# A change to a kernel

A Trainium2 kernel in raw Bass. Each change is traced through the code before it is run; then its result is given, and at the end why.

## The inputs

From the reference program:

~~~python
D_MODEL = 1024
BATCH = 1
SEQ = 512
DEPTH = 2
N_MIXERS = 2
N_A_LAYERS = (DEPTH + 1) // 2
N_B_LAYERS = DEPTH // 2
RMS_EPS = 1e-6
LRU_WIDTH = D_MODEL
LRU_HEADS = 4
LRU_BLOCK = LRU_WIDTH // LRU_HEADS
CONV_WIDTH = 4
LRU_C = 8.0
RWKV_HEAD = 64
RWKV_HEADS = D_MODEL // RWKV_HEAD
DECAY_LORA = 64
AAA_LORA = 64
GATE_LORA = 128
RWKV_GN_EPS = 64e-5
MEM_LEN = 256
MEM_HEADS = 4
MEM_HEAD_DIM = D_MODEL // MEM_HEADS
D_FF = 4 * D_MODEL
DEPTH_2 = 1
N_MEM = 256
EPS = 1e-6
HEAD_DIM = 64
DIL_PATTERNS = ((128, 1), (512, 4), (2048, 16))
N_GROUPS = len(DIL_PATTERNS)
ATTN_SLOTS = 4
ATTN_HEADS = N_GROUPS * ATTN_SLOTS
ATTN_WIDTH = ATTN_HEADS * HEAD_DIM
ATTN_OUT = ATTN_SLOTS * HEAD_DIM
ROT_DIM = HEAD_DIM // 4
ROPE_THETA = 500000.0
CONV_WIDTH_2 = 768
CONV_K = 3
MEM_HEAD_DIM_2 = 128
MEM_WIDTH = MEM_HEADS * MEM_HEAD_DIM_2
N_BRANCH = 3
IN_COLS = sum(IN_SIZES)
IN_SPLITS = tuple(int(c) for c in np.cumsum(IN_SIZES)[:-1])
N_EXPERT_GROUPS = 4
EXPERTS_PER_GROUP = 8
def setup_inputs(seed=0):
    out = dict(first_inputs(seed))
    for name, value in second_inputs(seed + 1).items():
        if name != "x":
            out[name + "_2"] = value
    return out
def setup_inputs(seed=0):
    import zlib
    import numpy as np
    out = dict(_drawn_inputs(seed))
    spreads = {}
    factors = {'a_gate_b': 7.372,
     'b_w1': 8.0,
     'b_w2': 8.0,
     'b_gn_b': 8.0,
     'g_mem_2': 8.0,
     'g_qn_attn_2': 8.0,
     'g_kn_attn_2': 8.0,
     'g_qn_mem_2': 8.0,
     'g_kn_mem_2': 8.0,
     'b_router_group_2': 33.897,
     'b_router_expert_2': 42.78,
     'g_ffn_2': 5.077}
    for name, (base, spread) in spreads.items():
        noise = np.random.default_rng([zlib.crc32(name.encode()), seed]).standard_normal(out[name].shape)
        drawn = base * np.exp(spread * noise) if base else spread * noise
        out[name] = __import__('jax').numpy.asarray(drawn.astype(out[name].dtype))
    for name, factor in factors.items():
        out[name] = (out[name] * factor).astype(out[name].dtype)
    return out
~~~

## The kernel

This version passes the check below. Parts that the changes do not touch are left out, as marked.

~~~python
from contextlib import ExitStack
import numpy as np
import concourse.bass as bass
from concourse import mybir
F32 = mybir.dt.float32
I32 = mybir.dt.int32
F32R = mybir.dt.float32r
U32 = mybir.dt.uint32
ALU = mybir.AluOpType
ACT = mybir.ActivationFunctionType
AX_X = mybir.AxisListType.X
P = 128
D = 1024
T = 512
DT = D // P
TT = T // P
# ... lines 17 to 19 left out
EPS = 1e-6
# ... lines 21 to 23 left out
HD = 64
CH = 32
GN_EPS = 64e-5
DECAY = float(np.exp(np.float32(-0.5)))
BIG = 1e30
# ... lines 29 to 31 left out
CAP = 64
# ... lines 33 to 38 left out
def param_columns():
    cols, at = {}, 0
    for name, n in [
        ("ln", 2 * 6 * 8), ("mem_norm", 8), ("conv_w", 32), ("conv_b", 8), ("b_in", 16),
        ("gate_b", 16), ("lam", 8), ("b_out", 8), ("mu", 48), ("w0", 8), ("a0", 8), ("k_k", 8),
# ... lines 44 to 47 left out
        at += n
    return cols, at
PCOL, NPAR = param_columns()
def const_columns():
    cols, width = {}, {}
    for region, name, n in [
# ... lines 54 to 60 stand in the diff
        cols[name] = (region, width.get(region, 0), n)
        width[region] = width.get(region, 0) + n
    return cols, width
CCOL, CWIDTH = const_columns()
def constants():
    c = {r: np.zeros((P, w), np.float32) for r, w in CWIDTH.items()}
    def put(name, a):
        region, at, n = CCOL[name]
        c[region][:, at:at + n] = a
    i = np.arange(P)
    put("ident", np.eye(P))
    put("ones", 1.0)
    put("blk", (i[:, None] // HD == i[None] // HD))
    put("reset", (np.arange(T) % CH != 0)[None].repeat(P, 0))
# ... lines 75 to 77 left out
    put("gmask", np.concatenate([strict, incl, strict, incl], 1))
    rot = np.zeros((P, P))
    for h in (0, HD):
        for d in range(8):
            rot[h + 8 + d, h + d] = -1.0
            rot[h + d, h + 8 + d] = 1.0
    put("rot", rot)
    d = i % HD
    inv = np.float32(500000.0) ** (-np.arange(0, 16, 2, dtype=np.float32) / np.float32(16))
    put("inv", np.where(d < 16, inv[d % 8], 0.0)[:, None])
# ... lines 88 to 99 stand in the diff
    put("beyond", (NE - 1.0 - np.arange(32))[None].repeat(P, 0))
    put("row", i[:, None])
    put("place", i[None].repeat(P, 0))
    return c
class Lin:
    def __init__(self, name, src, cols, k=D, kind="chan", evac="act", w=None, rows=TT,
# ... lines 106 to 113 left out
        self.after = after
        self.chunks, self.tiles = [], 0
        for c0 in range(0, cols, w):
            ww = min(w, cols - c0)
            for kg in range(self.kt // kc):
                self.chunks.append((kg, c0, ww))
            self.tiles += -(-ww // P) if kind == "chan" else rows
        self.rows = rows
    def dram(self, kg, c0, w):
        v = self.src.rearrange("(kt p) n -> p kt n", p=self.kp)
        return v[:, kg * self.kc:(kg + 1) * self.kc, c0:c0 + w]
# ... lines 125 to 160 left out
def program(nc, a, out, phases, known):
    ctx = ExitStack()
    with ctx:
# ... lines 164 to 170 left out
        def mark(name, key, by=1):
            s = sem(name)
            given[GROUP.get(name, name)] += by
            assert (name, key) not in marked, (name, key)
            marked[name, key] = given[GROUP.get(name, name)]
            return s, by
        def at(name, key):
            if known is None:
                return sem(name), 1
            v = known[name, key]
            return at(*v) if isinstance(v, tuple) else (sem(name), v)
        def sb(name, shape, dt=F32):
            return ctx.enter_context(nc.sbuf_tensor(name, shape, dt))
        def both(name, shape, pieces=1):
# ... lines 185 to 189 left out
        X = sb("X", [P, DT, T])
        H, HP = both("H", [P, DT, T + 4])
        Wr, WP = both("Wr", [P, 4, SLOT])
        A, AP = both("A", [P, 7 * 8, T], 7)
# ... lines 194 to 208 left out
        small = sb("small", [P, 256])
        eps_sb = sb("eps_sb", [P, 8])
        BK = ctx.enter_context(nc.psum_tensor("product_banks", [P, 4, T], F32))
# ... lines 212 to 218 left out
        S2 = ctx.enter_context(nc.psum_tensor("score_banks", [P, 2, T], F32))
        B6 = ctx.enter_context(nc.psum_tensor("turn_bank", [P, T], F32))
        B7 = ctx.enter_context(nc.psum_tensor("stat_bank", [P, T], F32))
        flat = Wr.rearrange("p r n -> p (r n)")
        def tile(n, k=None):
            return A[:, n, :] if k is None else A[:, n:n + k, :]
# ... lines 225 to 227 left out
        def cc(name, a0=0, n=None):
            r, first, m = CCOL[name]
            return con[r][:, first + a0:first + a0 + (m if n is None else n)]
# ... lines 231 to 233 left out
        def hn(k):
            return H[:, k, 4:]
# ... lines 236 to 247 left out
        def memory_plan(i, tag, after=None):
# ... lines 249 to 313 left out
        def last_use(L, n):
# ... lines 315 to 318 left out
            kg, c0, ww = L.chunks[n]
            t = -(-(c0 + ww) // P) - 1
            return (L.name, t) if kg == L.kt // L.kc - 1 else (L.name, t, kg)
        NU_, SIDE = 4 * TT, 3
        split_uses, split_from, run_of, split0, chunk_uses, run = [], [], [], {}, [], 0
        for L in plan:
            run += bool(L.chunks) and not L.split
            split0[L.name] = len(split_uses)
            for n in range(len(L.chunks)):
# ... lines 328 to 330 left out
                kg, c0, ww = L.chunks[n]
                for j in range(ww // P):
                    t = c0 // P + j
# ... lines 334 to 337 left out
        parts_slot, slot_before, region_free, last_in = [], [], {}, {}
        for s in range(len(split_uses)):
            two = split_uses[s][0] in ("r", "k_", "v_")
            order_ = [i for i in range(2 if two else 3)]
            i = min(order_, key=lambda i: last_in.get(i, -1))
# ... lines 343 to 349 stand in the diff
        def weight_parts(s):
            if parts_slot[s] == 2:
                v = third_parts.rearrange("p a (k n) -> p a k n", k=8)
            else:
                v = WP[:, 2 + parts_slot[s], :].rearrange("p (a k n) -> p a k n", a=2, k=8)
# ... lines 355 to 360 left out
        def weights_high(act, upto):
            for s in range(highs[0], min(upto + 1, len(split_uses))):
# ... lines 363 to 368 left out
                nc.scalar.activation(weight_parts(s)[0], loaded_part(s), ACT.Copy).then_inc(
# ... lines 370 to 378 left out
        def split_weights(pool, name, tiles_=None):
# ... lines 380 to 382 left out
            for s in range(lows[0], upto):
                hi, lo = weight_parts(s)
                pool.wait_ge(*at("weights_high", s))
                nc.gpsimd.tensor_tensor(lo, loaded_part(s), hi, ALU.subtract).then_inc(
                    *mark("weights_split", s))
            lows[0] = max(lows[0], upto)
        def high_part(act, key, dst, src, ready, **kw):
            for r in ready:
                act.wait_ge(*at(*r))
            nc.scalar.activation(dst, src, ACT.Copy, **kw).then_inc(*mark("high_part_ready", key))
        def low_part(dve, key, dst, src, hi):
            dve.wait_ge(*at("high_part_ready", key))
            nc.vector.tensor_tensor(dst, src, hi, ALU.subtract).then_inc(
# ... lines 396 to 421 left out
        def product(pe, name, rhs, ready, width=T, then=lambda t: None, **kw):
# ... lines 423 to 426 left out
            for n, (kg, c0, ww) in enumerate(L.chunks):
                w = slot_of(pe, name, n, L.kc, ww)
                for j in range(-(-ww // P)):
                    t, m = c0 // P + j, min(P, ww - j * P)
                    bank = bank_for(pe, name, t) if kg == 0 else psum_of(name, t)
# ... lines 432 to 441 left out
        def split_product(pe, L, rhs, ready, then, early=None):
# ... lines 443 to 447 left out
            for kg, c0, ww in L.chunks:
                for j in range(ww // P):
# ... lines 450 to 453 left out
                    hi, lo = weight_parts(s)
                    pe.wait_ge(*at("weights_split", s))
                    bank = bank_for(pe, L.name, t) if kg == 0 else psum_of(L.name, t)
# ... lines 457 to 470 left out
        def side_by_side(pe, L, rhs, n, square):
# ... lines 472 to 474 left out
            for k in range(L.kt):
                x_hi, x_lo = rhs(k)
                for t in range(SIDE):
# ... lines 478 to 481 left out
                    hi, lo = weights[t]
# ... lines 483 to 496 left out
        def take_product(act, name, t, ahead=True):
            if not by_name[name].split:
                return await_product(act, name, t)
            s = split_uses.index((name, t))
            weights_high(act, s)
            weights_ahead(act, s - 1)
            act.wait_ge(*at("products_done", (name, t)))
            if ahead:
                weights_ahead(act, s)
            return psum_of(name, t)
        def weights_after(act, name, t):
            weights_ahead(act, split_uses.index((name, t)))
        def product_rows(pe, name, lhs, ready, then=lambda t: None):
            L = by_name[name]
            for n, (kg, c0, ww) in enumerate(L.chunks):
                w = slot_of(pe, name, n, L.kc, ww)
                for m in range(L.rows):
                    bank = bank_for(pe, name, n * L.rows + m)
                    for k in range(L.kc):
                        for r in ready(k):
                            pe.wait_ge(*at(*r))
                        mm = pe.matmul(bank[:, 0:ww], lhs(k, m), w[:, k, :],
                                       start=(k == 0), stop=(k == L.kc - 1))
                    mm.then_inc(*mark("products_done", (name, n * L.rows + m)))
                    then(n * L.rows + m)
# ... lines 522 to 576 left out
        def branch_add(dve, n, t):
# ... lines 578 to 580 left out
            nc.vector.tensor_tensor(ACC, S2[:, t % 2, :], ACC, ALU.add).then_inc(
                *mark("squares_added", (n, t)))
        def branch_sum(pe, n):
# ... lines 584 to 587 left out
            pe.matmul(B7[:, :], ones, SQ[:, 1, :], start=False, stop=True).then_inc(
# ... lines 589 to 640 left out
        def arena(first):
            return lambda t: A[:, first + t, :]
        chain = [0]
        def link(dve, ins):
            chain[0] += 1
            ins.then_inc(sem("vector_step"), 1)
            dve.wait_ge(sem("vector_step"), chain[0])
        achain = [0]
        def alink(act, ins):
            achain[0] += 1
            ins.then_inc(sem("scalar_step"), 1)
# ... lines 652 to 658 left out
        def lru_act(act):
# ... lines 660 to 666 left out
            def projected(name, i):
                act.wait_ge(*at("products_read_by_dve", (name, i)))
                out_ = tile(i + 8 * (name == "w_u"))
# ... lines 670 to 692 left out
            for j in range(8):
                if j >= 2:
                    act.wait_ge(*at("gain_squared_ready", j - 2))
                nc.scalar.activation(TMP[:, j % 2, :], tile(24 + j), ACT.Exp,
                                     scale=small[:, j:j + 1])
                alink(act, nc.scalar.activation(tile(40 + j), tile(24 + j), ACT.Tanh,
                                                scale=small[:, 16 + j:17 + j]))
                nc.scalar.activation(tile(24 + j), tile(24 + j), ACT.Exp,
                                     scale=small[:, 16 + j:17 + j]).then_inc(
                    *mark("decay_ready", j))
            for j in range(8):
                act.wait_ge(*at("gain_squared_ready", j))
                nc.scalar.activation(tile(40 + j), tile(40 + j), ACT.Sqrt, scale=-1.0).then_inc(
# ... lines 706 to 713 left out
            for j in range(8):
                ps = take_product(act, "w_out", j, ahead=(j < 7))
                branch_square(act, "l0o", j, ps[:, :], bias=pc("b_out", j))
                nc.scalar.activation(tile(24 + j), ps[:, :], ACT.Identity, scale=gain(0, 1)(j),
                                     bias=small[:, 24 + j:25 + j]).then_inc(
# ... lines 719 to 721 left out
        def gates_pe(pe):
            for g in range(2):
# ... lines 724 to 726 left out
                for h in range(4):
                    for j in range(2):
                        t = g * 8 + h * 2 + j
                        bank = bank_for(pe, "gates", t)
# ... lines 731 to 743 left out
        def lru_dve(dve):
# ... lines 745 to 754 left out
            def convolved(j):
# ... lines 756 to 759 left out
                for s in (1, 2, 3):
                    ins = nc.vector.scalar_tensor_tensor(
# ... lines 762 to 765 left out
                    else:
                        ins.then_inc(*mark("conv_ready", j))
# ... lines 768 to 777 left out
            for j in range(8):
                dve.wait_ge(*at("products_read_by_act", ("gates", 8 + j)))
# ... lines 780 to 825 left out
        def take_key(act, tag, j):
            ps = take_product(act, tag + "k", j)
            nc.scalar.activation(key_tile(tag, j), ps[:, 0:M], ACT.Copy).then_inc(
                *mark("products_read_by_act", (tag + "k", j)))
        def take_value(act, tag, j):
            ps = take_product(act, tag + "v", j)
            nc.scalar.activation(value_rows(tag, j % 2, (j // 2) * 256, 256), ps[:, 0:256],
                                 ACT.Copy).then_inc(*mark("products_read_by_act", (tag + "v", j)))
        def attend_act(act, i, tag, prev, scale, heads, dt, g_in, g_out, own_mem):
# ... lines 835 to 847 left out
            for j in range(8):
                ps = take_product(act, tag + "o", j, ahead=(j < 7))
                branch_square(act, tag + "x", j, ps[:, :])
                nc.scalar.activation(tile(40 + j), ps[:, :], ACT.Copy, scale=gain(i, 3)(j)).then_inc(
# ... lines 852 to 859 left out
        def softmax_act(act, tag, h, scale):
# ... lines 861 to 863 left out
            for q in range(TT):
                nc.scalar.activation(probs(h)[:, q, :], scores[:, q, :], ACT.Exp,
                                     bias=small[:, 32 + 4 * (h % 2) + q:33 + 4 * (h % 2) + q],
                                     scale=scale,
                                     accum_out=small[:, 40 + 4 * (h % 2) + q:41 + 4 * (h % 2) + q]).then_inc(
                    *mark("probs_ready", (tag, h, q)))
        def turned_act(act, tag, h, dt):
            for m in range(MT):
# ... lines 872 to 874 left out
                nc.scalar.activation(turned(h, m), (B6 if m == 0 else B7)[:, :], ACT.Copy).then_inc(
                    *mark("turned_ready", (tag, h, m)))
            for d in range(dt):
# ... lines 878 to 883 left out
                nc.scalar.activation(tile(24 + j), psum_of(tag + "ov", j)[:, :], ACT.Copy).then_inc(
# ... lines 885 to 911 left out
        def mix_pe(pe, tag, h, dt):
            pe.wait_ge(*at("probs_normed", (tag, h)))
            pe.wait_ge(*at("products_read_by_act", (tag + "v", by_name[tag + "v"].tiles - 1)))
# ... lines 915 to 921 left out
            for d in range(dt):
                j = h * dt + d
                bank = bank_for(pe, tag + "ov", j)
# ... lines 925 to 929 left out
        def softmax_dve(dve, tag, h, scale):
# ... lines 931 to 937 left out
            for q in range(TT):
                ins = nc.vector.tensor_scalar(probs(h)[:, q, :], probs(h)[:, q, :],
                                              small[:, d0 + q:d0 + q + 1], None, ALU.mult)
            ins.then_inc(*mark("probs_normed", (tag, h)))
# ... lines 942 to 965 left out
        HNORM = [(half[:, 108 + j, :], M, "ones", P, pc("knm")) for j in range(4)] + \
# ... lines 967 to 971 left out
        def hnorm_act(act, lo, hi, between):
            def square(i):
                src, w = HNORM[i][0], HNORM[i][1]
                act.wait_ge(*at("products_read_by_act", HREADY[i]))
# ... lines 976 to 982 left out
            for i in range(lo, hi):
# ... lines 984 to 988 left out
                if i >= lo + 2:
                    act.wait_ge(*at("head_normed", i - 2))
                elif lo == 0:
                    act.wait_ge(*at("residual_free", 0))
                nc.scalar.activation(TMP[:, i % 2, 0:w], (B6, B7)[i % 2][:, 0:w], ACT.Sqrt,
                                     scale=1.0 / HNORM[i][3], bias=eps_col(EPS)).then_inc(
                    *mark("head_root", i))
        def hnorm_pe(pe, lo, first, last):
            for i in range(lo + first, lo + last + 1):
                pe.wait_ge(*at("head_square", i))
                if i >= lo + 2:
                    pe.wait_ge(*at("head_root", i - 2))
                elif lo == 0:
# ... lines 1002 to 1005 left out
                pe.matmul((B6, B7)[i % 2][:, 0:w], cc(HNORM[i][2]), SQ[:, i % 2, 0:w],
                          start=True, stop=True).then_inc(*mark("head_summed", i))
        def hnorm_dve(dve, lo, hi):
            for i in range(lo, hi):
                src, w, _, _, g = HNORM[i]
                dve.wait_ge(*at("head_root", i))
                s = TMP[:, i % 2, 0:w]
# ... lines 1013 to 1024 stand in the diff
            for c in (ROPE_C1, ROPE_C2, ROPE_C3):
                link(dve, nc.vector.scalar_tensor_tensor(out=ang, in0=k, scalar=-c, in1=ang,
                                                         op0=ALU.mult, op1=ALU.add))
            nc.vector.tensor_scalar(tile(19), ang, 3.1415925, -3.1415925, ALU.min, ALU.max).then_inc(
                *mark("angle_ready", 0))
# ... lines 1030 to 1032 left out
        def angles_act(act):
            act.wait_ge(*at("angle_ready", 0))
            nc.scalar.activation(tile(18), tile(19), ACT.Sin, scale=0.5).then_inc(
                *mark("half_sine_ready", 0))
            nc.scalar.activation(tile(19), tile(19), ACT.Sin).then_inc(*mark("sine_ready", 0))
        def rope_pe(pe):
            for i in range(12):
# ... lines 1040 to 1043 left out
                pe.matmul((B6, B7)[i % 2][:, :], cc("rot"), tile(i), start=True, stop=True).then_inc(
                    *mark("rotated", i))
        def rope_dve(dve):
            dve.wait_ge(*at("sine_ready", 0))
            dve.wait_ge(*at("head_normed", 19))
            for i in range(12):
                dve.wait_ge(*at("rotated", i))
                nc.vector.tensor_tensor(TMP[:, i % 2, :], (B6, B7)[i % 2][:, :], tile(19),
                                        ALU.mult).then_inc(*mark("rotated_read", i))
                link(dve, nc.vector.tensor_tensor(tile(i), tile(i), tile(18), ALU.mult))
                nc.vector.tensor_tensor(tile(i), tile(i), TMP[:, i % 2, :], ALU.add).then_inc(
# ... lines 1055 to 1171 stand in the diff
        def hn_parts2(k):
            return HP[:, k, 4:], LOW2[k]
        def gate_tile(b, j):
            return tile((34, 0, 8)[b] + j)
        def second_act(act, prev):
# ... lines 1177 to 1179 left out
                take_key(act, "c", j)
            norm_squares(act, "cn", xt, x_ready(prev))
            for j in range(4):
                take_value(act, "c", j)
            take(act, "cq", arena(16), ACT.Copy, n=4)
# ... lines 1185 to 1194 stand in the diff
                    turned_act(act, "c", h - 1, 1)
            turned_act(act, "c", 3, 1)
            def take_va(j):
                ps = take_product(act, "va", j)
                nc.scalar.activation(VA[:, j % TT, (j // TT) * 256:(j // TT + 1) * 256],
                                     ps[:, 0:256], ACT.Copy).then_inc(
                    *mark("products_read_by_act", ("va", j)))
# ... lines 1202 to 1210 stand in the diff
                    high_part(act, ("normed", i), SCP[:, i % 2, :], hn(i),
                              [("normed_in_parts", i - 2)] if i >= 2 else [])
                if 1 <= i <= DT:
                    act.wait_ge(*at("low_part_ready", ("normed", i - 1)))
                    nc.scalar.activation(HP[:, i - 1, 4:], SCP[:, (i - 1) % 2, :], ACT.Copy).then_inc(
                        *mark("normed_in_parts", i - 1))
            act.wait_ge(*at("slot_out", NU - 1))
            for n, first in (("cx", 0), ("cc", 6), ("cb", 12)):
                take(act, n, arena(first), ACT.Copy, n=6)
            for b in range(3):
                for j in range(8):
                    ps = take_product(act, f"gate{b}", j)
                    if b:
                        act.wait_ge(*at("conv2_ready", 5))
                    nc.scalar.activation(gate_tile(b, j), ps[:, :], ACT.Sigmoid).then_inc(
                        *mark("products_read_by_act", (f"gate{b}", j)))
# ... lines 1227 to 1230 left out
            nc.scalar.activation(small[:, 252:253], eps_col(1.0), ACT.Sqrt)
            for j in range(8):
                take_product(act, "wout2", j)
                gained_act(act, j)
        def second_pe(pe):
# ... lines 1236 to 1240 left out
            product(pe, "cq", hn, lambda k: [("normed_ready", ("cn", k))])
            pe.wait_ge(*at("loaded_conC", 0))
            product(pe, "qa", hn, lambda k: [], then=lambda t: hnorm_pe(pe, 0, t, t))
            hnorm_pe(pe, 0, 6, 7)
            product(pe, "ka", hn, lambda k: [])
            for h in range(5):
                if h < 4:
# ... lines 1248 to 1261 stand in the diff
            branch = (arena(32), arena(18), arena(24))
            ready = (lambda k: [("slot_out_read", NU - 1)], lambda k: [("conv2_ready", k)],
                     lambda k: [("products_read_by_act", ("cov", k))])
            for b in range(3):
                product(pe, f"gate{b}", hn_parts2, lambda k: [])
# ... lines 1267 to 1272 left out
        def second_dve(dve):
            if "B" not in phases:
                memory_norm(dve, "c")
            norm_apply(dve, "cn", xt, hn, lambda t: pc("g_mix", t))
            nc.vector.memset(small[:, 254:255], 0.0).then_inc(*mark("residual_free", 0))
            hnorm_dve(dve, 0, 8)
            for h in range(4):
                softmax_dve(dve, "c", h, P ** -0.5)
# ... lines 1281 to 1293 stand in the diff
                u, y = tile(j), tile(18 + j)
                for n in ("cx", "cc", "cb"):
                    dve.wait_ge(*at("products_read_by_act", (n, j)))
                link(dve, nc.vector.tensor_tensor(u, u, tile(6 + j), ALU.mult))
                link(dve, nc.vector.tensor_scalar(y, u, pc("conv2", 6 + j), None, ALU.mult))
# ... lines 1299 to 1306 left out
            for b in range(3):
                for j in range(8):
                    dve.wait_ge(*at("products_read_by_act", (f"gate{b}", j)))
# ... lines 1310 to 1313 left out
                    if b:
                        dve.wait_ge(*at("products_read_by_dve", (f"proj{b}", j)))
                        ins = nc.vector.tensor_tensor(tile(42 + j), tile(42 + j), dst, ALU.add)
                        if b == 1:
                            link(dve, ins)
                        else:
                            ins.then_inc(*mark("merged", j))
# ... lines 1321 to 1347 left out
        CNT, NB, BEND, BST, JUMP = (lbf[:, 840 + 32 * i:872 + 32 * i] for i in range(5))
        BF_ = lbf[:, 1004:1004 + NX]
        TMPB = tmf[:, 0:7 * NE].rearrange("p (c n) -> p c n", c=7)
# ... lines 1351 to 1370 left out
        DSUMS = [lbf[:, 1000:1004], lbf[:, 1004 + NX:1008 + NX]]
        FIRST = SQ[:, 0, :].rearrange("p (m r) -> p m r", m=TT)
        def square_of_row(t):
            return LW if t == 0 else SQ[:, 1, :] if t == DT - 1 else (B6, B7)[t % 2][:, :]
        def gained_act(act, t):
            act.wait_ge(*at("products_read_by_dve", ("wout2", t)))
            nc.scalar.activation(hn(t), X[:, t, :], ACT.Copy, scale=pc("g_ffn", t)).then_inc(
# ... lines 1378 to 1401 left out
        def route_dve(dve):
# ... lines 1403 to 1409 left out
            for m in range(TT):
                ins = nc.vector.scalar_tensor_tensor(
# ... lines 1412 to 1441 left out
            for c in range(7):
                ins = nc.vector.tensor_scalar(TMPB[:, c, :], CNT, float(CAP * (c + 1)), None,
# ... lines 1444 to 1461 left out
            nc.vector.memset(small[:, 253:254], 0.0).then_inc(*mark("rows_known", 0))
            for m in range(TT):
                ins = nc.vector.tensor_scalar(FIRST[:, m, :], cc("place"), DSUMS[0][:, m:m + 1], None,
                                              ALU.is_equal)
            link(dve, ins)
            for m in range(TT):
                ins = nc.vector.scalar_tensor_tensor(
                    out=FIRST[:, m, :], in0=cc("place"), scalar=DSUMS[1][:, m:m + 1],
                    in1=FIRST[:, m, :], op0=ALU.is_equal, op1=ALU.add)
            ins.then_inc(*mark("first_places_ready", 0))
# ... lines 1472 to 1483 left out
        def route_act(act):
# ... lines 1485 to 1498 left out
            nc.scalar.activation(EXG, SHG, ACT.Exp).then_inc(*mark("group_exp_ready", 0))
            act.wait_ge(*at("margin_ready", 0))
            nc.scalar.activation(EX, DM, ACT.Exp).then_inc(*mark("margin_exp_ready", 0))
# ... lines 1502 to 1686 left out
        def pair_rows_act(act, b):
# ... lines 1688 to 1690 left out
            for g in range(2):
                nc.scalar.activation(XT[b % 2][:, g * T:(g + 1) * T], (B6, B7)[g][:, :],
                                     ACT.Copy).then_inc(*mark("pair_rows_ready", (b, g)))
            if 0 < b < len(PAIRS) - 2:
                load_rows(act, b + 2)
        def pair_silu_act(act, b):
# ... lines 1697 to 1701 left out
            nc.scalar.activation(HROW[b % 2][:, :], BK[:, 0, :], ACT.Silu).then_inc(
                *mark("silu_ready", b))
        def hidden_turn_act(act, b):
# ... lines 1705 to 1707 left out
            nc.scalar.activation(HT[b % 2], S2[:, 0, :], ACT.Copy).then_inc(
                *mark("hidden_turned_ready", b))
        def pair_out_act(act, b):
# ... lines 1711 to 1713 left out
            for n in range(2):
                nc.scalar.activation(YR[b % 2][:, n * T:(n + 1) * T], BK[:, 2 + n, :],
                                     ACT.Copy).then_inc(*mark("pair_output_ready", (b, n)))
# ... lines 1717 to 1732 left out
        def experts_dve(dve):
            for b in range(len(PAIRS)):
                dve.wait_ge(*at("silu_ready", b))
                dve.wait_ge(*at("unit_used", ("up", b)))
                nc.vector.tensor_tensor(HROW[b % 2], BK[:, 1, :], HROW[b % 2], ALU.mult).then_inc(
# ... lines 1738 to 1752 left out
        def combine_dve(dve):
            for m in range(TT):
                for k in range(2):
                    dve.wait_ge(*at(f"gathered{4 * k + m}", 0))
                    dve.wait_ge(*at("rows_ready", ("xr", 3, 1)))
                    ins = nc.vector.scalar_tensor_tensor(
# ... lines 1759 to 1762 left out
                    else:
                        ins.then_inc(*mark("token_done", m))
# ... lines 1765 to 1773 left out
        def mlp_act(act, i, tag, prev):
            early_parts_act(act, tag + "n", gain(i, 4), x_ready(prev), arena(40))
            for h in range(2):
# ... lines 1777 to 1796 left out
                if h == 0:
                    for j in range(8):
                        ps = take_product(act, tag + "down0", j)
                        nc.scalar.activation(tile(32 + j), ps[:, :], ACT.Copy).then_inc(
                            *mark("products_read_by_act", (tag + "down0", j)))
                else:
                    for j in range(8):
# ... lines 1804 to 1806 left out
                        nc.scalar.activation(tile(32 + j), tile(32 + j), ACT.Copy,
                                             scale=gain(i, 5)(j)).then_inc(
# ... lines 1809 to 1821 left out
        def mlp_dve(dve, i, tag):
# ... lines 1823 to 1838 left out
            for j in range(8):
                ps = await_product(dve, tag + "down1", j)
                dve.wait_ge(*at("products_read_by_act", (tag + "down0", j)))
# ... lines 1842 to 1870 left out
        MIX_PARTS = {0: parts(16, 48), 2: parts(16, 48),
# ... lines 1872 to 1876 left out
        def mix_act(act, m):
            i, name = MIX[m]
            for t in range(8):
# ... lines 1880 to 1883 left out
                nc.scalar.activation(mixbuf(m, t), hn(t), ACT.Copy,
                                     scale=comp[:, i * 8 + t:i * 8 + t + 1]).then_inc(
# ... lines 1886 to 1897 left out
        def take(act, name, dst, func, bias=None, n=8, rows=P):
            for j in range(n):
                ps = take_product(act, name, j)
                kw = {} if bias is None else {"bias": pc(bias, j)}
                nc.scalar.activation(dst(j), ps[0:rows, :], func, **kw).then_inc(
                    *mark("products_read_by_act", (name, j)))
        def rwkv_act(act, prev):
# ... lines 1905 to 1930 left out
            for j in range(8):
# ... lines 1932 to 1934 left out
                nc.scalar.activation(tile(16 + j), ps[:, :], ACT.Copy).then_inc(
# ... lines 1936 to 1939 left out
                nc.scalar.activation(TMP[:, j % 2, :], (B6, B7)[j % 2][:, :], ACT.Sqrt).then_inc(
                    *mark("kk_root", j))
            for j in range(8):
# ... lines 1943 to 1946 left out
                nc.scalar.activation(tile(24 + j), tile(24 + j), ACT.Exp, scale=-DECAY).then_inc(
                    *mark("decays_ready", (j, 0)))
                nc.scalar.activation(TMP[:, j % 2, :], tile(40 + j), ACT.Exp, scale=DECAY).then_inc(
                    *mark("decays_ready", (j, 1)))
                nc.scalar.activation(tile(40 + j), tile(40 + j), ACT.Exp, scale=-DECAY).then_inc(
                    *mark("decays_ready", (j, 2)))
                act.wait_ge(*at("decays_ready", (j, 2)))
                nc.scalar.activation(Pc[:, j, :], tile(40 + j)[:, CH - 1:T:CH], ACT.Copy).then_inc(
                    *mark("chunk_decay_ready", j))
            for m in range(TT):
                for g in range(2):
# ... lines 1958 to 1960 left out
                    nc.scalar.activation(VR[:, m, g * 512:(g + 1) * 512],
                                         (B6, B7)[g][:, :], ACT.Copy).then_inc(
# ... lines 1963 to 1988 left out
            for j in range(8):
                ps = take_product(act, "w_o", j, ahead=(j < 7))
                branch_square(act, "l1o", j, ps[:, :])
                nc.scalar.activation(tile(40 + j), ps[:, :], ACT.Copy, scale=gain(1, 1)(j)).then_inc(
# ... lines 1993 to 1995 left out
        def rows_act(act, tl):
            for n in range(3):
                for g in range(2):
                    act.wait_ge(*at("turned", (tl, n, g)))
                    nc.scalar.activation(ROW[:, n, g * 512:(g + 1) * 512],
                                         (B6, B7)[g][:, :], ACT.Copy).then_inc(
# ... lines 2002 to 2259 left out
        def y_dve(dve, tl):
            dve.wait_ge(*at("av_ready", (tl, 7)))
            for u in range(2):
                dve.wait_ge(*at("wkv_done", (tl, u)))
                y = A[64 * u:64 * u + 64, Y0:Y0 + 8, tl * P:(tl + 1) * P]
                for g in range(2):
                    ins = nc.vector.tensor_tensor(
# ... lines 2267 to 2339 left out
        def rwkv_dve(dve):
# ... lines 2341 to 2346 left out
            for m, (i, name) in enumerate(MIX):
# ... lines 2348 to 2354 left out
                for t in range(8) if m in MIX_PARTS else ():
                    hi, lo = MIX_PARTS[m](t)
# ... lines 2357 to 2457 left out
        def gn_act(act):
# ... lines 2459 to 2470 left out
            for j in range(8):
# ... lines 2472 to 2476 left out
                nc.scalar.activation(TMP[:, j % 2, :], (B6, B7)[j % 2][:, :], ACT.Sqrt,
                                     scale=1.0 / HD, bias=eps_col(GN_EPS)).then_inc(
# ... lines 2479 to 2628 left out
        def _(dve):
            if "D" in phases:
                nc.vector.memset(LB[:, :, :], 0.0).then_inc(*mark("zeros_set", 0))
            for v, j in EPSC.items():
                ins = nc.vector.memset(eps_sb[:, j:j + 1], v)
# ... lines 2634 to 2699 left out
~~~

## The check

Each version is built for the chip and then run in the instruction-level simulator with its race detector on. The run must end, and the outputs must be finite and agree with the reference within bounds. A version can fail by a data race, a semaphore race, a deadlock, NaN or inf, wrong values, a read of memory that it has not written, or a refusal by the build. The simulator fills memory that was never written with NaN and refuses most reads of bytes that still belong to an earlier tile. The race detector takes semaphore waits and drains, with what follows from them, as order. Queue order serves between TensorE's matmuls and transposes, except in the row-tile case below; on another engine it does not order a compute instruction's write after an earlier compute instruction's read, whatever the distance. It also counts as data races, when nothing orders them, two engines on one PSUM bank and 32-partition quadrant, reads included; two matmuls from different row tiles of one tiling mode into one bank and quadrant; and two Pool instructions in which different Q7 cores both read or both write the same 16 partitions, the cores being counted from each operand's start partition. A wait on an engine's compute instruction covers its earlier compute instructions. Most reads of SBUF or PSUM bytes last written under another tensor's name are refused, padding included.

## Change 1, to the kernel above

~~~diff
--- before.py
+++ after.py
@@ -54,7 +54,7 @@
         ("all", "ident", 128), ("all", "ones", 128), ("all", "blk", 128),
         ("B", "reset", 512), ("B", "gmask", 512),
         ("C", "rot", 128), ("C", "inv", 1), ("C", "ropeon", 1), ("C", "ropeoff", 1),
-        ("C", "m1", 384), ("C", "m2", 896), ("C", "m3", 512),
+        ("C", "m1", 896), ("C", "m23", 256),
         ("D", "tri", 128), ("D", "tie", 32), ("D", "extra", NX), ("D", "first", 32),
         ("D", "beyond", 32), ("D", "row", 1), ("D", "place", 128),
     ]:
@@ -88,12 +88,11 @@
     put("ropeon", (d < 16)[:, None])
     put("ropeoff", (d >= 16)[:, None])
     put("tri", i[:, None] < i[None])
-    delta = np.arange(384)[None] - 128 - i[:, None]
-    put("m1", np.where(np.abs(delta) <= 64, 0.0, -BIG))
-    delta = np.arange(896)[None] - 384 - i[:, None]
-    put("m2", np.where((np.abs(delta) <= 256) & (delta % 4 == 0), 0.0, -BIG))
-    delta = np.arange(512)[None] - i[:, None]
-    put("m3", np.where(delta % 16 == 0, 0.0, -BIG))
+    same_class = i[None] - i[:, None]
+    put("m1", np.concatenate([np.where(np.abs(4 * same_class + c) <= 64, 0.0, -BIG)
+                              for c in range(-3, 4)], 1))
+    put("m23", np.concatenate([np.where(np.abs(same_class) <= 64, 0.0, -BIG),
+                               np.where(same_class % 4 == 0, 0.0, -BIG)], 1))
     put("tie", (64.0 - np.arange(32))[None].repeat(P, 0))
     put("extra", np.arange(NX)[None].repeat(P, 0))
     put("first", (CAP * np.arange(32))[None].repeat(P, 0))
@@ -343,7 +342,7 @@
             parts_slot.append(i)
             slot_before.append(last_in.get(i))
             last_in[i] = s
-        for name, free in (("w_o", ("rb_kept", (TT - 1, 7))), ("cx", ("masked", (NU_ - 1, 2)))):
+        for name, free in (("w_o", ("rb_kept", (TT - 1, 7))), ("cx", ("masked", (NU_ - 1, 1)))):
             if name in split0:
                 first = next(s for s in range(split0[name], len(split_uses)) if parts_slot[s] == 2)
                 region_free[first] = free
@@ -1013,12 +1012,17 @@
                 link(dve, nc.vector.reciprocal(s, s))
                 nc.vector.scalar_tensor_tensor(out=src, in0=src, scalar=g, in1=s, op0=ALU.mult,
                                                op1=ALU.mult).then_inc(*mark("head_normed", i))
+        def by_class(v):
+            return v.rearrange("p (i r) -> p r i", r=4)
+        def class_order(v):
+            return v.rearrange("p (r i) -> p r i", r=4)
         def angles_dve(dve):
             dve.wait_ge(*at("loaded_conC", 0))
             dve.wait_ge(*at("loaded_positions", 0))
             dve.wait_ge(*at("head_normed", 7))
             ang, k = TMP[:, 0, :], TMP[:, 1, :]
-            link(dve, nc.vector.tensor_copy(ang, tile(20).bitcast(I32)))
+            link(dve, nc.vector.tensor_copy(class_order(ang),
+                                            by_class(tile(20).bitcast(I32))))
             link(dve, nc.vector.tensor_scalar(ang, ang, cc("inv"), None, ALU.mult))
             link(dve, nc.vector.tensor_scalar(k, ang, 1.0 / (2 * np.pi), MAGIC, ALU.mult, ALU.add))
             link(dve, nc.vector.tensor_scalar(k, k, -MAGIC, None, ALU.add))
@@ -1055,117 +1059,101 @@
                     *mark("roped", i))
         UNITS = [(s, n) for s in range(4) for n in range(TT)]
         VA = A[:, 12:18, :].rearrange("p a t -> p (a t)").rearrange("p (m c) -> p m c", m=TT)
-        def near(n):
-            return max(0, n - 1), min(TT - 1, n + 1)
-        def score_set(i):
-            return [BK[:, 0, :], BK[:, 1, :], BK[:, 2, :]] if i % 2 == 0 else \
-                [BK[:, 3, :], S2[:, 0, :], S2[:, 1, :]]
-        def key_blocks(n):
-            lo, hi = near(n)
-            return [(0, m) for m in range(lo, hi + 1)] + [(g, m) for g in (1, 2) for m in range(TT)]
-        def unit_scores(i, n):
-            w = P * len(key_blocks(n))
-            v = A[:, 34 + 3 * (i % 2):37 + 3 * (i % 2), :].rearrange("p a t -> p (a t)")
-            return v[:, 0:w]
+        SCORES = 6 * P
+        def score_banks(i):
+            return (BK[:, 0:2, :], BK[:, 2:4, :], S2[:, :, :])[i % 3].rearrange("p a t -> p (a t)")
+        def unit_scores(i):
+            return A[:, 34 + 2 * (i % 3):36 + 2 * (i % 3), :].rearrange("p a t -> p (a t)")[:, 0:SCORES]
         def unit_turned(i):
             return A[:, 40 + 3 * (i % 2):43 + 3 * (i % 2), :].rearrange("p a t -> p (a t)")
-        def fills(n):
-            b = key_blocks(n)
-            return [b[k:k + 4] for k in range(0, len(b), 4)]
+        def blocks_of(n):
+            return [(0, m) for m in range(TT)] + [(1, n), (2, n)]
+        FILLS = ((0, 4), (4, 2))
+        def slot_out(i, s):
+            return score_banks(i)[64 * (s % 2):64 * (s % 2) + 64, SCORES:SCORES + P]
         def dil_scores_pe(pe, i):
             s, n = UNITS[i]
             pe.wait_ge(*at("roped", 11))
-            if i >= 2:
-                pe.wait_ge(*at("slot_out_read", i - 2))
-                pe.wait_ge(*at("masked", (i - 2, 2)))
+            if i >= 3:
+                pe.wait_ge(*at("masked", (i - 3, 1)))
             else:
                 pe.wait_ge(*at("products_read_by_act", ("va", 11)))
                 pe.wait_ge(*at("probs_ready", ("c", 3, TT - 1)))
-            lo, hi = near(n)
             r = slice(64 * (s % 2), 64 * (s % 2) + 64)
             for g in range(3):
-                k0, k1 = (lo * P, (hi + 1) * P) if g == 0 else (0, T)
+                if g == 1 and i >= 3:
+                    pe.wait_ge(*at("slot_out_read", i - 3))
                 t = 2 * g + s // 2
-                mm = pe.matmul(score_set(i)[g][:, 0:k1 - k0], tile(t)[r, n * P:(n + 1) * P],
+                k0, k1 = (0, T) if g == 0 else (n * P, (n + 1) * P)
+                c0 = 0 if g == 0 else T + (g - 1) * P
+                mm = pe.matmul(score_banks(i)[:, c0:c0 + k1 - k0], tile(t)[r, n * P:(n + 1) * P],
                                tile(6 + t)[r, k0:k1], start=True, stop=True)
             mm.then_inc(*mark("dil_scores_done", i))
         def dil_mix_pe(pe, i):
             s, n = UNITS[i]
             pe.wait_ge(*at("dil_normed", i))
-            for f, blocks in enumerate(fills(n)):
-                g = 3 * i + f
-                if g >= 2:
-                    pe.wait_ge(*at("dil_turned_read", divmod(g - 2, 3)))
+            for f, (k0, nk) in enumerate(FILLS):
+                if i:
+                    pe.wait_ge(*at("dil_turned_read", (i - 1, f)))
                 else:
                     pe.wait_ge(*at("rotated_read", 11))
-                bank = (B6, B7)[g % 2]
-                for k in range(len(blocks)):
-                    c = (4 * f + k) * P
-                    mm = pe.transpose(bank[:, k * P:(k + 1) * P], unit_scores(i, n)[:, c:c + P],
+                bank = (B6, B7)[f]
+                for k in range(nk):
+                    c = (k0 + k) * P
+                    mm = pe.transpose(bank[:, k * P:(k + 1) * P], unit_scores(i)[:, c:c + P],
                                       ident)
                 mm.then_inc(*mark("dil_turned", (i, f)))
-            out_ = score_set(i)[0][64 * (s % 2):64 * (s % 2) + 64, 0:P]
-            blocks = key_blocks(n)
+            blocks = blocks_of(n)
             for k, (g, m) in enumerate(blocks):
                 pe.wait_ge(*at("dil_turned_read", (i, k // 4)))
                 h = 4 * g + s
-                mm = pe.matmul(out_, VA[:, m, h * HD:(h + 1) * HD],
+                mm = pe.matmul(slot_out(i, s), VA[:, m, h * HD:(h + 1) * HD],
                                unit_turned(i)[:, k * P:(k + 1) * P],
                                start=(k == 0), stop=(k == len(blocks) - 1))
             mm.then_inc(*mark("slot_out", i))
         def dil_mask_dve(dve, i):
             s, n = UNITS[i]
             dve.wait_ge(*at("dil_scores_done", i))
-            if i >= 2:
-                dve.wait_ge(*at("dil_turned", (i - 2, 2)))
-            lo, hi = near(n)
-            sc_ = unit_scores(i, n)
-            w0 = (hi + 1 - lo) * P
-            c0 = 64 + 8 * (i % 2)
-            for g in range(3):
-                a0, w = (0, w0) if g == 0 else (w0 + (g - 1) * T, T)
-                mask = (cc("m1", (lo - n + 1) * P, w0), cc("m2", (3 - n) * P, T), cc("m3"))[g]
-                ins = nc.vector.tensor_tensor_reduce(out=sc_[:, a0:a0 + w], in0=score_set(i)[g][:, 0:w],
-                                               in1=mask, scale=1.0, scalar=-3e38, op0=ALU.add,
-                                               op1=ALU.max, accum_out=small[:, c0 + g:c0 + g + 1])
-                ins.then_inc(*mark("masked", (i, g)))
-            dve.wait_ge(*at("masked", (i, 2)))
-            link(dve, nc.vector.tensor_reduce(small[:, c0 + 3:c0 + 4], small[:, c0:c0 + 3], AX_X,
-                                              ALU.max))
+            if i >= 3:
+                dve.wait_ge(*at("dil_turned", (i - 3, 1)))
+            c0 = 64 + 8 * (i % 3)
+            for g, (a0, w, mask) in enumerate(((0, T, cc("m1", (3 - n) * P, T)),
+                                               (T, 2 * P, cc("m23")))):
+                nc.vector.tensor_tensor_reduce(
+                    out=unit_scores(i)[:, a0:a0 + w], in0=score_banks(i)[:, a0:a0 + w], in1=mask,
+                    scale=1.0, scalar=-3e38, op0=ALU.add, op1=ALU.max,
+                    accum_out=small[:, c0 + g:c0 + g + 1]).then_inc(*mark("masked", (i, g)))
+            dve.wait_ge(*at("masked", (i, 1)))
+            link(dve, nc.vector.tensor_tensor(small[:, c0 + 3:c0 + 4], small[:, c0:c0 + 1],
+                                              small[:, c0 + 1:c0 + 2], ALU.max))
             nc.vector.tensor_scalar(small[:, c0 + 4:c0 + 5], small[:, c0 + 3:c0 + 4], -0.125,
                                     None, ALU.mult).then_inc(*mark("dil_max_ready", i))
         def dil_norm_dve(dve, i):
-            s, n = UNITS[i]
-            c0 = 64 + 8 * (i % 2)
+            c0 = 64 + 8 * (i % 3)
             dve.wait_ge(*at("dil_exp_ready", i))
             link(dve, nc.vector.reciprocal(small[:, c0 + 5:c0 + 6], small[:, c0 + 5:c0 + 6]))
-            nc.vector.tensor_scalar(unit_scores(i, n), unit_scores(i, n),
-                                    small[:, c0 + 5:c0 + 6], None, ALU.mult).then_inc(
-                *mark("dil_normed", i))
+            nc.vector.tensor_scalar(unit_scores(i), unit_scores(i), small[:, c0 + 5:c0 + 6], None,
+                                    ALU.mult).then_inc(*mark("dil_normed", i))
         def dil_out_dve(dve, i):
             s, n = UNITS[i]
             r = slice(64 * (s % 2), 64 * (s % 2) + 64)
             dve.wait_ge(*at("slot_out", i))
-            nc.vector.tensor_copy(tile(32 + s // 2)[r, n * P:(n + 1) * P],
-                                  score_set(i)[0][r, 0:P]).then_inc(*mark("slot_out_read", i))
+            nc.vector.tensor_copy(by_class(tile(32 + s // 2)[r, :])[:, n, :], slot_out(i, s)).then_inc(
+                *mark("slot_out_read", i))
         def dil_exp_act(act, i):
-            s, n = UNITS[i]
-            c0 = 64 + 8 * (i % 2)
+            c0 = 64 + 8 * (i % 3)
             act.wait_ge(*at("dil_max_ready", i))
-            nc.scalar.activation(unit_scores(i, n), unit_scores(i, n), ACT.Exp,
+            nc.scalar.activation(unit_scores(i), unit_scores(i), ACT.Exp,
                                  bias=small[:, c0 + 4:c0 + 5], scale=0.125,
                                  accum_out=small[:, c0 + 5:c0 + 6]).then_inc(
                 *mark("dil_exp_ready", i))
         def dil_turn_act(act, i):
-            s, n = UNITS[i]
-            for f, blocks in enumerate(fills(n)):
-                g = 3 * i + f
+            for f, (k0, nk) in enumerate(FILLS):
                 act.wait_ge(*at("dil_turned", (i, f)))
                 if i >= 2:
                     act.wait_ge(*at("slot_out", i - 2))
-                w = P * len(blocks)
-                nc.scalar.activation(unit_turned(i)[:, 4 * f * P:4 * f * P + w],
-                                     (B6, B7)[g % 2][:, 0:w], ACT.Copy).then_inc(
+                nc.scalar.activation(unit_turned(i)[:, k0 * P:(k0 + nk) * P],
+                                     (B6, B7)[f][:, 0:nk * P], ACT.Copy).then_inc(
                     *mark("dil_turned_read", (i, f)))
         NU = len(UNITS)
         LOW2 = [high(n) for n in (28, 29, 30, 31, 50, 51, 52, 53)]
@@ -1185,10 +1173,13 @@
             def take_qa(j):
                 if j < 6:
                     ps = take_product(act, "qa", j)
-                    nc.scalar.activation(tile(j), ps[:, :], ACT.Copy).then_inc(
+                    nc.scalar.activation(class_order(tile(j)), by_class(ps), ACT.Copy).then_inc(
                         *mark("products_read_by_act", ("qa", j)))
             hnorm_act(act, 0, 8, take_qa)
-            take(act, "ka", arena(6), ACT.Copy, n=6)
+            for j in range(6):
+                ps = take_product(act, "ka", j)
+                nc.scalar.activation(class_order(tile(6 + j)), by_class(ps), ACT.Copy).then_inc(
+                    *mark("products_read_by_act", ("ka", j)))
             for h in range(4):
                 softmax_act(act, "c", h, P ** -0.5)
                 if h:
@@ -1202,9 +1193,9 @@
             angles_act(act)
             hnorm_act(act, 8, 20, take_va)
             first_highs(act, "cx", 2)
-            for i in range(NU + 1):
-                if i:
-                    dil_turn_act(act, i - 1)
+            for i in range(NU + 2):
+                if i >= 2:
+                    dil_turn_act(act, i - 2)
                 if i < NU:
                     dil_exp_act(act, i)
                 if i < DT:
@@ -1248,14 +1239,14 @@
                     scores_pe(pe, "c", h, 1)
                 if h:
                     mix_pe(pe, "c", h - 1, 1)
-            product_rows(pe, "va", lambda k, m: hn(k)[:, m * P:(m + 1) * P], lambda k: [],
+            product_rows(pe, "va", lambda k, m: by_class(hn(k))[:, m, :], lambda k: [],
                          then=lambda t: hnorm_pe(pe, 8, t, t))
             rope_pe(pe)
-            for i in range(NU + 1):
+            for i in range(NU + 2):
                 if i < NU:
                     dil_scores_pe(pe, i)
-                if i:
-                    dil_mix_pe(pe, i - 1)
+                if i >= 2:
+                    dil_mix_pe(pe, i - 2)
             pe.wait_ge(*at("slot_out_read", NU - 1))
             for n in ("cx", "cc", "cb"):
                 product(pe, n, hn_parts2, lambda k: [("normed_in_parts", k)])
@@ -1281,13 +1272,13 @@
             angles_dve(dve)
             hnorm_dve(dve, 8, 20)
             rope_dve(dve)
-            for i in range(NU + 1):
-                if i:
+            for i in range(NU + 3):
+                if i >= 3:
+                    dil_out_dve(dve, i - 3)
+                if 1 <= i <= NU:
                     dil_norm_dve(dve, i - 1)
                 if i < NU:
                     dil_mask_dve(dve, i)
-                if i:
-                    dil_out_dve(dve, i - 1)
                 if i < DT:
                     low_part(dve, ("normed", i), LOW2[i], hn(i), SCP[:, i % 2, :])
             for j in range(6):
~~~

### Trace

1. The diff, hunk by hunk.
- Constants: `m1` 384→896 columns, `m2`/`m3` replaced by `m23` of 256. Region C goes from 128+3+1792 = 1923 to 128+3+1152 = 1283 columns.
- `constants()`: the masks are built in class order.
- Free key for `cx`: `("masked", (NU_ - 1, 1))`.
- `by_class`/`class_order` are added, and the angle copy permutes positions.
- Units: two-bank score sets modulo 3 over BK 0-1, BK 2-3 and S2; SBUF scores in tiles 34-39; fills of 4 and 2 blocks in B6 and B7; statistics at `64 + 8 * (i % 3)`.
- ACT permutes `qa` and `ka`. Loops lengthen: ACT NU+2, PE NU+2, DVE NU+3. `va` rows are taken with stride 4.

2. Are the masks right? Token 4i+r sits at position 128r+i. Partition is the query and column the key, so `same_class` is key minus query and the token distance is 4*same_class + (m-n). `cc("m1", (3 - n) * P, T)` selects blocks 3-n to 6-n, meaning c = -n to 3-n, which is m-n for m = 0..3. For n=0 the columns are 384:896; for n=3 they are 0:512. Group 1 asked |delta| <= 256 and delta%4==0: same class only, |same_class| <= 64. Group 2 asked delta%16==0: same class and same_class%4==0. Blocks dropped in groups 1 and 2 formerly had zero probability. The diagonal is always allowed, so no row is empty. Both `put` widths match (7*128, 2*128).

3. Does every operand of the attention have one order? `activation(class_order(tile(j)), by_class(ps), ...)` places token 4i+r at 128r+i for `qa`, and `ka` alike in tiles 6..11. The head norms of tiles 0..11 act per column. The angle copy writes TMP in class order from natural positions in tile 20, and `rope_dve` multiplies matching columns. `by_class(hn(k))[:, m, :]` puts class m on the rows of `VA[:, m]`. The memory query `cq` stays natural through `take`. The result goes to `by_class(tile(32 + s // 2)[r, :])[:, n, :]`, columns 4i+n, so `proj0` receives natural order. All three agree.

4. Are the strided operands legal? ACT reads PSUM fp32 and writes SBUF fp32 as 4 by 128 patterns; VectorE copies int32 to fp32 in SBUF; the stationary operand is a 128-column stride-4 fp32 pattern. Partitions stay in dim 0, and offsets are element-aligned. `tensor_tensor_reduce` has one PSUM tensor input and one SBUF mask. Nothing here touches PSUM from Pool.

5. Do matmul outputs stay in a bank? g=0 writes columns 0:512, one bank. g=1 writes 512:640, g=2 640:768, and `slot_out` 768:896, all in the second. Is a start flag harmful there? The Trainium skill's PSUM page says that `first_mm` clears bits and not data over the bank and quadrants. The two score products are single matmuls, so nothing later accumulates into them. The six-matmul output group has no other matmul between its members, and the transposes before it go to B6/B7.

6. Bank reuse, trips 0, 1, 2: sets BK0-1, BK2-3, S2. All three are behind `("va", 11)` and `probs_ready ("c", 3, TT - 1)`, which now also guard i=2. Trip 3 returns to BK0-1: it waits `masked (0,1)` before g=0, and `slot_out_read 0` before g=1. Between these, VectorE may read slot 0's output in BK1 while PE writes BK0: different banks. The slot group of unit i starts after `dil_normed i`, which VectorE issues after both masks of i were waited on. Units 3 and 4 use row tiles 0 and 64 but different sets; 1 and 4 share a set and are ordered through `masked (1,1)`. No conflict.

7. B6 and B7: the fill f transposes of unit i wait `dil_turned_read (i - 1, f)`, ACT's last read of that very bank. Unit 0 waits `rotated_read 11`. ACT reads after `dil_turned (i, f)`. `k // 4` gives 0 for blocks 0-3 and 1 for 4-5, matching copies to columns 0:512 and 512:768 of `unit_turned`. Its modulo-2 reuse is held by ACT's wait on `slot_out i-2`.

8. SBUF scores: 768 columns inside two tiles of 512; tiles 34-35, 36-37, 38-39 are the same span as before, and 40-45 is separate. Unit 3 writes 34-35 after `dil_turned (0, 1)`, which follows both fills' reads. That also follows `dil_normed 0`, hence ACT's exp of unit 0.

9. Statistics: unit 3 reuses 64-69. Does ACT's `accum_out` into c0+5 overtake VectorE's read of it for unit 0? `dil_max_ready 3` comes after VectorE waited for `dil_turned (0,1)`, which needed `dil_normed 0`. The bias column c0+4 is rewritten after `dil_exp_ready 0` was waited on. Reads of the two maxima follow the wait on `masked (i, 1)`; the max and the reciprocal each go through `link`. Columns 80-85 are new; printed nearby users hold 32-47, 252 and 254. Any other user of columns 80-85 is in lines left out.

10. Can the longer pipeline deadlock? Trip i on PE: scores(i) needs VectorE's out(i-3), first in its trip i, needing slot_out(i-3) from PE trip i-1. mix(i-2) needs norm(i-2), VectorE trip i-1, and ACT's turn(i-2), first in ACT trip i, needing only PE's transposes. Their bank waits need ACT trip i-1. VectorE mask(i) needs scores(i) and transposes(i-3), PE trip i-1. ACT exp(i) needs mask(i), and `low_part` at the end of VectorE trip i needs ACT's high part after exp(i). The parts copy needs `low_part_ready i-1`. Every edge points backward, e.g. trip 8 needs units 5, 6 and 8 in order.

11. Last trips, NU=16: PE trip 17 mixes unit 15; ACT trip 17 turns 15; VectorE trip 16 norms 15 and trip 18 copies out 15. `1 <= i <= NU` norms each unit once. PE then waits `slot_out_read NU-1` before BK serves `cx`, and ACT waits `slot_out NU-1` before overwriting tiles 0-17.

12. The `cx` key: `masked (15,1)` is the last reader of the masks and is marked. Where `third_parts` and the constants are allocated is left out. It needs 2*8*128 = 2048 columns, more than region C had even at 1923, so region C's old width alone cannot have sized its home. Any hidden wait on a third mask key also cannot be seen.

13. Weighing: no printed line leads to a fault. The riskiest new access is the reuse of a second score bank while the old output is still there; `pe.wait_ge(*at("slot_out_read", i - 3))` before g=1 closes it. The remaining doubt is in unseen users of columns 80-85, of the constants' layout and of the removed key. The forecast is that the version passes.

Verdict before the run: it passes the check (chance of passing: 87 in 100).

### Result

The version passed the check.

## Why change 1 passed

A near version failed with a data race:

~~~text
PsumBankConflict: PSUM bank conflict (core 0): PE WRITE(stat_bank) and the earlier Activation READ(stat_bank) both use PSUM bank 7, partitions 0-31, and nothing orders them: the earlier instruction is Activation instruction #1366 and engine PE is only synchronized with Activation instructions through #1365.
Prior Instruction I-4569 : ACT Activation wait:S[dilated_products]>=5 out=[dt.float32@A_set+20992:[[28672, 128], [1, 256]]] in=[dt.float32@stat_bank_set:[[512, 128], [1, 256]], 0, 1, 0] func=ActivationFunctionType.Copy  update:S[dilated_by_scalar]++1
[cut]
~~~

From that version to this one:

~~~diff
--- before.py
+++ after.py
@@ -1070,6 +1070,6 @@
             return [(0, m) for m in range(TT)] + [(1, n), (2, n)]
         FILLS = ((0, 4), (4, 2))
-        def slot_out(s):
-            return B7[64 * (s % 2):64 * (s % 2) + 64, 2 * P:3 * P]
+        def slot_out(i, s):
+            return score_banks(i)[64 * (s % 2):64 * (s % 2) + 64, SCORES:SCORES + P]
         def dil_scores_pe(pe, i):
             s, n = UNITS[i]
@@ -1082,4 +1082,6 @@
             r = slice(64 * (s % 2), 64 * (s % 2) + 64)
             for g in range(3):
+                if g == 1 and i >= 3:
+                    pe.wait_ge(*at("slot_out_read", i - 3))
                 t = 2 * g + s // 2
                 k0, k1 = (0, T) if g == 0 else (n * P, (n + 1) * P)
@@ -1094,6 +1096,4 @@
                 if i:
                     pe.wait_ge(*at("dil_turned_read", (i - 1, f)))
-                    if f:
-                        pe.wait_ge(*at("slot_out_read", i - 1))
                 else:
                     pe.wait_ge(*at("rotated_read", 11))
@@ -1108,5 +1108,5 @@
                 pe.wait_ge(*at("dil_turned_read", (i, k // 4)))
                 h = 4 * g + s
-                mm = pe.matmul(slot_out(s), VA[:, m, h * HD:(h + 1) * HD],
+                mm = pe.matmul(slot_out(i, s), VA[:, m, h * HD:(h + 1) * HD],
                                unit_turned(i)[:, k * P:(k + 1) * P],
                                start=(k == 0), stop=(k == len(blocks) - 1))
@@ -1139,5 +1139,5 @@
             r = slice(64 * (s % 2), 64 * (s % 2) + 64)
             dve.wait_ge(*at("slot_out", i))
-            nc.vector.tensor_copy(by_class(tile(32 + s // 2)[r, :])[:, n, :], slot_out(s)).then_inc(
+            nc.vector.tensor_copy(by_class(tile(32 + s // 2)[r, :])[:, n, :], slot_out(i, s)).then_inc(
                 *mark("slot_out_read", i))
         def dil_exp_act(act, i):
~~~

The output product starts while the scalar engine may still be copying fill 1. Its first four matmuls wait only for `dil_turned_read (i, 0)`, since `k // 4` is 0 for k = 0..3; key (i, 1) comes at k = 4.

In the near version `slot_out(s)` lay in B7, columns 256:384, beside fill 1 in columns 0:256. The message fits exactly. The Activation read covers 256 columns of `stat_bank` and writes `A_set+20992`, which is 41 × 512, the start of `unit_turned` columns 512:768 for an even unit. PE is ordered only through #1365, likely the fill 0 copy. The PE writer is not named; it is likely the k = 0 output matmul, and the wait value 5 suggests unit 0.

Disjoint columns do not help. The rule, in the message and the Trainium skill's PSUM page, goes by bank and quadrant.

Here `return score_banks(i)[64 * (s % 2):64 * (s % 2) + 64, SCORES:SCORES + P]` puts the output in the second score bank, already read by the masks before `dil_normed i`. The bank's next writer is held by `if g == 1 and i >= 3:` with its wait on `slot_out_read`, which takes over from the B7 wait removed before fill 1's transposes.

On a chip. No chip run of this version is shown, and a pass in the simulator leaves that open.

The trace in hindsight. The forecast was right. Steps 5 to 7 decided it: output in the second score bank, B6 and B7 left to transposes and copies, reuse held by `slot_out_read`. They never spell out that the k = 0 matmul overlaps the fill 1 copy, the hazard that the move avoids.

Step 10 is false in "needing only PE's transposes": `dil_turn_act` also has `act.wait_ge(*at("slot_out", i - 2))`, so turning unit i-2 needs `slot_out` of unit i-4, from PE trip i-2. No cycle follows.

Step 12 rested on left-out lines and a guessed size for `third_parts`; step 9 left other users of columns 80-85 open. The pass settles both for the simulator, and the hidden third mask key too.

To carry over. When a product's output shares a PSUM bank with data another engine is still copying out, check which copy its first matmul waits for, by bank and quadrant rather than by column. When the output moves to another bank, check that the bank's next writer waits for the output's reader.
